# A change to a kernel

A Trainium2 kernel in raw Bass for eight cores. Each change is traced through the code before it is run; then its result is given, and at the end why.

## The inputs

From the reference program:

~~~python
D_MODEL = 2048
BATCH = 4
SEQ = 2048
DEPTH = 1
N_META = 16
S5_WIDTH = 1024
S5_GROUP = 16
S5_GROUPS = S5_WIDTH // S5_GROUP
S5_STATE = 64
N_DIR = 2
CONV_WIDTH = 1024
CONV_K = 3
FFN_HIDDEN = ((math.ceil(8 * D_MODEL / 3) + 255) // 256) * 256
IN_COLS = S5_WIDTH + 3 * CONV_WIDTH + 2 * D_MODEL
RMS_EPS = 1e-6
DT_MIN = 1e-3
DT_MAX = 1e-1
LAM_RE_MAX = -1e-4
kernel_name = 'hybrid_s5_shortconv_gated_encoder_block'
def setup_inputs(seed: int = 0) -> dict:
    key = jax.random.key(seed)
    ks = jax.random.split(key, 32)
    f32 = jnp.float32
    G, P, Q = S5_GROUPS, S5_STATE, S5_GROUP
    def nrm(k, shape, scale):
        return jax.random.normal(k, shape, f32) * scale
    x = nrm(ks[0], (BATCH, SEQ, D_MODEL), 1.0)
    meta = nrm(ks[1], (N_META, D_MODEL), 1.0)
    g_mix_pre = 1.0 + nrm(ks[2], (DEPTH, D_MODEL), 0.02)
    g_mix_post = 1.0 + nrm(ks[3], (DEPTH, D_MODEL), 0.02)
    g_ffn_pre = 1.0 + nrm(ks[4], (DEPTH, D_MODEL), 0.02)
    g_ffn_post = 1.0 + nrm(ks[5], (DEPTH, D_MODEL), 0.02)
    w_in = nrm(ks[6], (DEPTH, D_MODEL, IN_COLS), D_MODEL ** -0.5)
    gate_b = nrm(ks[7], (DEPTH, 2 * D_MODEL), 0.01)
    n_idx = jnp.arange(P, dtype=f32)
    lam_re = -0.5 + nrm(ks[8], (DEPTH, N_DIR, G, P), 0.01)
    lam_im = math.pi * n_idx + nrm(ks[9], (DEPTH, N_DIR, G, P), 0.01)
    log_dt = jax.random.uniform(ks[10], (DEPTH, N_DIR, G), f32,
                                math.log(DT_MIN), math.log(DT_MAX))
    b_re = nrm(ks[11], (DEPTH, N_DIR, G, P, Q), (2.0 * Q) ** -0.5)
    b_im = nrm(ks[12], (DEPTH, N_DIR, G, P, Q), (2.0 * Q) ** -0.5)
    c_re = nrm(ks[13], (DEPTH, N_DIR, G, Q, P), (2.0 * P) ** -0.5)
    c_im = nrm(ks[14], (DEPTH, N_DIR, G, Q, P), (2.0 * P) ** -0.5)
    d_skip = nrm(ks[15], (DEPTH, S5_WIDTH), 1.0)
    w_glu = nrm(ks[16], (DEPTH, S5_WIDTH, S5_WIDTH), S5_WIDTH ** -0.5)
    b_glu = nrm(ks[17], (DEPTH, S5_WIDTH), 0.01)
    w_s_up = nrm(ks[18], (DEPTH, S5_WIDTH, D_MODEL), S5_WIDTH ** -0.5)
    conv_w = nrm(ks[19], (DEPTH, CONV_K, CONV_WIDTH), CONV_K ** -0.5)
    conv_b = nrm(ks[20], (DEPTH, CONV_WIDTH), 0.01)
    w_c_up = nrm(ks[21], (DEPTH, CONV_WIDTH, D_MODEL), CONV_WIDTH ** -0.5)
    w_o = nrm(ks[22], (DEPTH, D_MODEL, D_MODEL), D_MODEL ** -0.5)
    w_ffn_in = nrm(ks[23], (DEPTH, D_MODEL, 2 * FFN_HIDDEN), D_MODEL ** -0.5)
    w_ffn_out = nrm(ks[24], (DEPTH, FFN_HIDDEN, D_MODEL), FFN_HIDDEN ** -0.5)
    return {'x': x, 'meta': meta, 'g_mix_pre': g_mix_pre, 'g_mix_post': g_mix_post,
            'g_ffn_pre': g_ffn_pre, 'g_ffn_post': g_ffn_post, 'w_in': w_in, 'gate_b': gate_b,
            'lam_re': lam_re, 'lam_im': lam_im, 'log_dt': log_dt, 'b_re': b_re, 'b_im': b_im,
            'c_re': c_re, 'c_im': c_im, 'd_skip': d_skip, 'w_glu': w_glu, 'b_glu': b_glu,
            'w_s_up': w_s_up, 'conv_w': conv_w, 'conv_b': conv_b, 'w_c_up': w_c_up,
            'w_o': w_o, 'w_ffn_in': w_ffn_in, 'w_ffn_out': w_ffn_out}
~~~

## The kernel

This version passes the check below. Parts that the changes do not touch are left out, as marked.

~~~python
import math
from contextlib import ExitStack
import numpy as np
import ml_dtypes
import concourse.bass as bass
import concourse.mybir as mybir
from concourse.ap import AP
from concourse.bass_utils import run_bass_kernel_spmd
F32 = mybir.dt.float32
BF16 = mybir.dt.bfloat16
I32 = mybir.dt.int32
ALU = mybir.AluOpType
AF = mybir.ActivationFunctionType
D = 2048
NTOK = 1024
NROW = 2080
NCH = 260
FFN = 5632
NFC = FFN // 128
TWO_PI = 2.0 * math.pi
SIN_S = 1.0 - 1e-5
MAGIC = 1.5 * 2.0 ** 23
NCORES = 8
LO = 16512
HI = 229376
NPOS = (130, 258)
HELD = (0, 2, 4)
LATE = (6, 8, 12, 14)
EARLY = (1, 3, 5, 7, 9, 10, 11, 13, 15)
TABLE_SET = {AF.Sqrt: "sqrt", AF.Exp: "exp", AF.Gelu_apprx_tanh: "gelu", AF.Sin: "silu", AF.Tanh: "silu", AF.Silu: "silu"}
def mk(v, dims, off=0):
    return AP(v.tensor, v.offset + off, [list(v.ap[0])] + [list(d) for d in dims])
class Op:
    def __init__(self, idx, eng, fns, cost, deps, prio, dma, slot, table, lag):
        self.idx, self.eng, self.fns, self.cost, self.deps = idx, eng, fns, cost, deps
        self.prio, self.dma, self.slot, self.table, self.lag = prio, dma, slot, table, lag
        self.is_output = False
class Sched:
    ENG = ("pe", "act", "dve", "pool", "sp")
    DMA_RATE = 330e3
    PIECE = 8
    BASE = {"A": 0, "S": 100000, "M": 300000}
    BASE_D = {"pe": 200000, "act": 50000, "dve": 50000, "pool": 50000, "sp": 50000}
    def __init__(self, nc, stack):
        self.nc, self.stack = nc, stack
        self.eng = {"pe": nc.tensor, "act": nc.scalar, "dve": nc.vector, "pool": nc.gpsimd, "sp": nc.sync}
        self.ops = []
        self.last_w, self.readers, self.seen = {}, {}, set()
        self.inherit, self.touch, self.tiles = {}, {}, []
        self.stream = "A"
        self.sub = None
    def tile(self, name, shape, dtype, addr):
        nbytes = int(np.prod(shape[1:])) * (2 if dtype == BF16 else 4)
        lo, hi = addr, addr + nbytes
        assert LO + hi <= HI, ("SBUF overflow", name, hi)
        assert name not in self.touch, name
        self.inherit[name] = [n for (n, a, b) in self.tiles if a < hi and lo < b]
        self.touch[name] = set()
        self.tiles.append((name, lo, hi))
        return self.nc.alloc_sbuf_tensor_at(name, list(shape), dtype, offset=LO + addr)
    def add(self, eng, fns, cost, reads, writes, dma=None, slot=None, table=None, lag=0.0, early=0):
        idx = len(self.ops)
        deps = set()
        for k in list(reads) + list(writes):
            tn = k[0] if isinstance(k, tuple) else k
            if k not in self.seen:
                self.seen.add(k)
                for n in self.inherit.get(tn, ()):
                    deps |= self.touch[n]
            if tn in self.touch:
                self.touch[tn].add(idx)
        for k in reads:
            if k in self.last_w:
                deps.add(self.last_w[k])
            if isinstance(k, tuple) and k[0] == "ps":
                for r in self.readers.get(k, ()):
                    if self.ops[r].eng != eng:
                        deps.add(r)
        for k in writes:
            rd = self.readers.get(k, ())
            deps.update(rd)
            if k in self.last_w and not rd:
                deps.add(self.last_w[k])
        for k in reads:
            self.readers.setdefault(k, []).append(idx)
        for k in writes:
            self.last_w[k] = idx
            self.readers[k] = []
        base = self.BASE_D[eng] if self.stream == "D" else self.BASE[self.stream]
        if eng == "pe" and self.stream == "S":
            base = -50000
        prio = ((base + self.sub if self.sub is not None else base) - early, idx)
        self.ops.append(Op(idx, eng, fns, cost, deps, prio, dma, slot, table, lag))
        return self.ops[-1]
    def order(self):
# ... lines 96 to 98 left out
        for o in self.ops:
            left[o.idx] = len(o.deps)
            for d in o.deps:
                users[d].append(o.idx)
        ready = {e: [] for e in self.ENG}
        at = [0.0] * n
        end = [0.0] * n
        for o in self.ops:
            if left[o.idx] == 0:
                ready[o.eng].append(o.idx)
        free = {e: 0.0 for e in self.ENG}
        dma_free = 0.0
        table = None
        out = []
        self.start_at = at
        while len(out) < n:
            best = None
            for e in self.ENG:
                if not ready[e]:
                    continue
                t = max(free[e], min(at[i] for i in ready[e]))
                i = min((i for i in ready[e] if at[i] <= t + 0.09), key=lambda i: self.ops[i].prio)
                t = max(t, at[i])
                if best is None or t < best[0]:
                    best = (t, i, e)
            t, i, e = best
            o = self.ops[i]
            ready[e].remove(i)
            cost = o.cost
            if o.table is not None and o.table != table:
                cost += 1.3
                table = o.table
            free[e] = t + cost
            if o.dma is not None:
                s = max(t + cost, dma_free)
                dma_free = s + o.dma / self.DMA_RATE
# ... lines 135 to 137 left out
            at[i] = t
            out.append(i)
            for u in users[i]:
                left[u] -= 1
                lat = 0.25 if self.ops[u].eng != e else 0.0 if e == "pe" else 0.08
                at[u] = max(at[u], end[i] + lat + self.ops[u].lag)
                if left[u] == 0:
                    ready[self.ops[u].eng].append(u)
        self.model_end = max(end)
        return out
    def emit(self):
        seq = self.order()
        sem = {e: self.stack.enter_context(self.nc.semaphore("s_" + e)) for e in self.ENG}
# ... lines 151 to 154 left out
        def wait(e, src, val):
            if src == e and e == "pe":
                return
            if src not in cnt:
                val = dcnt[src]
            if known[e].get(src, 0) >= val:
                return
            known[e][src] = val
            self.eng[e].wait_ge(sem[src] if src in cnt else dsem[src], val)
        for i in seq:
# ... lines 165 to 172 left out
            if o.dma is not None:
                if o.slot not in dsem:
                    dsem[o.slot] = self.stack.enter_context(self.nc.semaphore("d_" + o.slot))
# ... lines 176 to 188 left out
        self.n_sems = len(dsem) + len(cnt)
    def dma(self, q, out, in_, nbytes, slot, reads=(), writes=(), is_output=False, lag=0.0):
        o = self.add(q, [lambda e: e.dma_start(out=out, in_=in_)], 1.0 if q == "pool" else 0.4, reads, writes, dma=nbytes, slot=slot, lag=lag)
        o.is_output = is_output
    def mms(self, items, reads, writes, lag=0.0):
        def one(o, l, r, st, sp):
            return lambda e: e.matmul(o, lhsT=l, rhs=r, start=st, stop=sp)
        n = self.PIECE if self.stream == "D" else len(items)
        for i in range(0, len(items), n):
            part = items[i:i + n]
            self.add("pe", [one(*it[:5]) for it in part], sum(max(0.025, it[5] / 2400.0 + 0.0025) for it in part), reads, writes, lag=lag)
    def transposes(self, items, reads, writes, early=100000):
        def one(o, i, idn):
            return lambda e: e.transpose(out=o, in_=i, identity=idn)
        self.add("pe", [one(*it) for it in items], 0.08 * len(items), reads, writes, early=early)
    def act(self, out, in_, func, n, reads, writes, bias=0.0, scale=1.0, accum=None):
        ap = (not isinstance(bias, float)) + (not isinstance(scale, float))
        cost = 0.19 + 0.09 * ap + n / 1200.0 + (0.19 if accum is not None else 0.0)
        kw = {} if accum is None else {"accum_out": accum}
        if func == AF.Copy and isinstance(scale, float) and scale == 1.0:
            fn = lambda e: e.copy(out=out, in_=in_)
        elif isinstance(bias, float) and bias == 0.0:
            fn = lambda e: e.activation(out=out, in_=in_, func=func, scale=scale, **kw)
        else:
            fn = lambda e: e.activation(out=out, in_=in_, func=func, bias=bias, scale=scale, **kw)
        self.add("act", [fn], cost, reads, writes, table=TABLE_SET.get(func))
    def tt(self, out, a, b, op, n, reads, writes, f=1.0):
        self.add("dve", [lambda e: e.tensor_tensor(out=out, in0=a, in1=b, op=op)], (n * f + 151) / 960.0, reads, writes)
    def stt(self, out, in0, scalar, in1, op0, op1, n, reads, writes):
        self.add("dve", [lambda e: e.scalar_tensor_tensor(out=out, in0=in0, scalar=scalar, in1=in1, op0=op0, op1=op1)],
                 (n + 151) / 960.0, reads, writes)
    def ts(self, out, in0, s1, s2, op0, op1, n, reads, writes, f=0.5):
        if s2 is None:
            fn = lambda e: e.tensor_scalar(out=out, in0=in0, scalar1=s1, scalar2=None, op0=op0)
        else:
            fn = lambda e: e.tensor_scalar(out=out, in0=in0, scalar1=s1, scalar2=s2, op0=op0, op1=op1)
        self.add("dve", [fn], (n * f + 151) / 960.0, reads, writes)
    def scan(self, out, d0, d1, n, reads, writes):
        self.add("dve", [lambda e: e.tensor_tensor_scan(out=out, data0=d0, data1=d1, initial=0.0, op0=ALU.mult, op1=ALU.add)],
                 (2 * n + 151) / 960.0, reads, writes)
    def copy(self, out, in_, n, reads, writes, f=1.0):
        self.add("dve", [lambda e: e.tensor_copy(out=out, in_=in_)], (n * f + 151) / 960.0, reads, writes)
    def memset(self, out, val, reads, writes):
        self.add("dve", [lambda e: e.memset(out, val)], 0.07, reads, writes)
    def fill(self, out, val, reads, writes):
        self.add("pool", [lambda e: e.memset(out, val)], 0.15, reads, writes)
    def recip(self, out, in_, reads, writes):
        self.add("dve", [lambda e: e.reciprocal(out=out, in_=in_)], 0.17, reads, writes)
    def rsum(self, out, in_, reads, writes):
        self.add("dve", [lambda e: e.tensor_reduce(out=out, in_=in_, axis=mybir.AxisListType.X, op=ALU.add)], 0.17, reads, writes)
def build_nc():
    nc = bass.Bass("TRN2", target_bir_lowering=False)
    with ExitStack() as stack:
        S = Sched(nc, stack)
        _program(nc, S)
        S.emit()
    print("model", round(S.model_end, 1), "us,", S.n_sems, "semaphores")
    return nc
def _program(nc, S):
    def din(name, shape, dt=F32):
        return nc.dram_tensor(name, list(shape), dt, kind="ExternalInput").ap()
    def scratch(name, shape, dt):
        return nc.dram_tensor(name, list(shape), dt, kind="Internal").ap()
    xseq = din("xseq", [NROW, D])
# ... lines 253 to 258 left out
    gains_d = din("gains", [4, 128, D])
# ... lines 260 to 266 left out
    out_d = nc.dram_tensor("out", [NTOK, D], F32, kind="ExternalOutput").ap()
# ... lines 268 to 270 left out
    gs_d = scratch("gs_d", [16, 128, NTOK], F32)
    hs_d = scratch("hs_d", [NTOK, D], F32)
    ps = [nc.alloc_psum_tensor("ps%d" % i, [128, 512], F32) for i in range(8)]
    pools = {"s": [0, 1, 2, 3], "a": [4, 5], "t": [6, 7], "d": [4, 5, 6, 7], "all": list(range(8))}
    rr = {"s": 0, "a": 0, "t": 0, "d": 0, "all": 0}
    def bank(p):
        i = pools[p][rr[p] % len(pools[p])]
        rr[p] += 1
        return ps[i], ("ps", i)
    def flat(ap):
        n = len(ap.ap) - 1
        names = "abcdef"[:n]
        return ap.rearrange("p " + " ".join(names) + " -> p (" + " ".join(names) + ")")
    cb = S.tile("cb", [128, 464], BF16, 0)
    kpos = S.tile("kpos", [128, 260], F32, 928)
    vecs = S.tile("vecs", [128, 136], F32, 1984)
    hb = S.tile("hb", [128, 40], F32, 2528)
    small = S.tile("small", [128, 64], F32, 2688)
# ... lines 289 to 292 left out
    V_GB, V_BGLU, V_CW, V_CB, V_DSK = 0, 32, 40, 64, 72
    hT = S.tile("hT", [128, 16, 1026], BF16, 3072)
    XIN = [S.tile("xin%d" % i, [128, D], F32, a) for i, a in enumerate((35904, 44096, 52288, 197248))]
    xslot = lambda i: i if i < 4 else (i - 4) % 3
    gpre = S.tile("gpre", [128, D], F32, 60480)
    XS = [S.tile("xs%d" % i, [128, D], BF16, 68672 + 4096 * i) for i in range(2)]
    slot_of = lambda i: (0, 1, 4, 5)[i % 4] if i < 9 else i % 2 if i < 14 else i % 4
    wus = S.tile("wus", [128, 8, 16, 128], BF16, 76864)
    XSE = [S.tile("xs%d" % (4 + i), [128, D], BF16, 109632 + 4096 * i) for i in range(2)]
    XS = dict(enumerate(XS + [None, None] + XSE))
    hTf = S.tile("hTf", [128, 16, 512], BF16, 109632)
    ubuf = S.tile("ubuf", [128, 8, 8, 130], BF16, 126016)
    uedge = S.tile("uedge", [128, 8, 32], BF16, 142656)
    hTe = S.tile("hTe", [128, 16, 32], BF16, 143168)
    tiles = [("own", t) for t in range(6)] + [("edge", 0)] + [("own", t) for t in range(6, 8)] + [("far", t) for t in range(8)]
    def load_x(i):
        kind, t = tiles[i]
        xb, key = XIN[xslot(i)], ("xin%d" % xslot(i),)
        slot = "xin%d" % xslot(i)
        if kind == "edge":
            S.dma("sp", xb[0:16, :], xseq[0:16, :], 131072, slot, writes=[key + (0,)])
            S.dma("sp", xb[16:32, :], xseq[NROW - 16:NROW, :], 131072, slot, writes=[key + (1,)])
        else:
            r0 = 16 + 128 * t + (1024 if kind == "far" else 0)
            for h in range(2 if i == 3 else 1):
                c = slice(1024 * h, 1024 * h + 1024) if i == 3 else slice(0, D)
                S.dma("sp", xb[:, c], xseq[r0:r0 + 128, c], 524288 if i == 3 else 1048576, slot + "h" * h, writes=[key + (h,)] if i == 3 else [key + (0,), key + (1,)])
    g96 = S.tile("g96", [128, 128], F32, 208320)
    gpt = S.tile("gpt", [128, 128], BF16, 208832)
    expo = S.tile("expo", [128, 18 * 64], F32, 159808)
    lam = S.tile("lam_s", [128, 192], F32, 207552)
# ... lines 324 to 330 left out
    GP = [("gpt", q) for q in range(3)]
# ... lines 332 to 343 left out
    GPRE = [("gpre", w) for w in range(4)]
# ... lines 345 to 349 left out
    def norm(i):
        kind, t = tiles[i]
        P = 32 if kind == "edge" else 128
        xb, xk = XIN[xslot(i)], [("xin%d" % xslot(i), 0), ("xin%d" % xslot(i), 1)]
# ... lines 354 to 362 left out
        S.act(sc, sc, AF.Sqrt, 1, [ck], [ck], bias=1e-6, scale=1.0 / D)
# ... lines 364 to 396 left out
    def uproj(src, keys, j0, nj, far):
        off = 0 if far else 2
        for m in range(8):
            pb, pk = bank("a")
            w = 128 * nj
            S.mms([(pb[:, 0:w], wus[:, m, k, :], src[:, k, :], k == 0, k == 15, w) for k in range(16)],
                  [("wus", m)] + keys, [pk])
            S.act(ubuf[:, m, j0:j0 + nj, off:off + 128], pb[:, 0:w].rearrange("p (j n) -> p j n", j=nj), AF.Copy, w,
                  [pk], [("ubuf", m, j0 // 2 + q) for q in range(nj // 2)])
            if j0 + nj == 8:
                uout(m, far)
    def uout(m, far):
        S.dma("act", u_d[far, m], flat(ubuf[:, m, :, :]), 266240, "uo%d%d" % (far, m), reads=[("ubuf", m, q) for q in range(5)],
              writes=[("u_d", m, far)])
    def uedge_copy(far):
        src = mk(uedge[:], [[32, 8], [1, 8], [8, 2]], off=16 * far)
        dst = mk(ubuf[:], [[1040, 8], [130, 8], [1, 2]], off=128 * far)
        S.copy(dst, src, 128, ["uedge"], [("ubuf", m, 4) for m in range(8)])
# ... lines 415 to 440 left out
    S.stream = "S"
    for (dst, src, n, name) in ((lam, lam_d, 98304, "lam_s"), (vecs, vecs_d, 69632, "vecs"), (kpos, cf_d, 133120, "kpos")):
        S.dma("sp", dst[:], src, n, name, reads=[("small", 5)], writes=[name])
    tbK = S.tile("tbK", [128, 2, 18 * 64], F32, 146496)
    wtab = S.tile("wtab", [128, 2, 8 * 64], F32, 155712)
    sm = S.tile("sm", [128, 12, 64], F32, 208320)
    TT = [S.tile("tt%d" % i, [128, 18 * 64], F32, 172672 + 4608 * i) for i in range(6)]
    qi = S.tile("qi", [128, 18 * 64], I32, 172672 + 4608 * 6)
# ... lines 449 to 452 left out
    LRE, LIM, LDT = lam[:, 0:64], lam[:, 64:128], lam[:, 128:192]
    (s_lr, s_dt, s_ldt, s_th, s_zr, s_zi, s_den, s_t1, s_t2, s_t3, s_rho, s_phi) = range(12)
    def sv(i):
        return sm[:, i, :]
    def sk(i):
        return ("sm", i)
    NT = 18 * 64
    def range_reduce(r, x, q, n, keys):
        rk, xk, qk = keys
        S.ts(q, x, 1.0 / TWO_PI, None, ALU.mult, None, n, [xk], [qk])
        S.stt(r, q, -TWO_PI, x, ALU.mult, ALU.add, n, [qk, xk], [rk])
# ... lines 464 to 470 left out
    K_ = ["tt%d" % i for i in range(6)]
# ... lines 472 to 475 left out
    S.act(SS, T1, AF.Sin, NT, [K_[4]], [K_[2]], scale=SIN_S)
    S.act(T2, T1, AF.Abs, NT, [K_[4]], [K_[5]])
    S.act(CC, T2, AF.Sin, NT, [K_[5], ("small", 63)], [K_[3]], bias=halfpi, scale=-SIN_S)
    ARE, AIM = tbK[:, 0, :], tbK[:, 1, :]
# ... lines 480 to 500 left out
    WR, WI = wtab[:, 0, :], wtab[:, 1, :]
# ... lines 502 to 507 left out
    ASUM, WSUM = ARE[:, 512:1024], AIM[:, 512:1024]
# ... lines 509 to 515 left out
    S.stream = "A"
    for i in range(2, 4):
        XS[i] = S.tile("xs%d" % i, [128, D], BF16, 189056 + 4096 * i)
    for i in range(7, len(tiles)):
        stage_a(i)
    S.stream = "S"
    PT = S.tile("ptmp", [128, 2, 1024], F32, 159808)
    Wt = S.tile("Wt", [128, 2, 8, 128], BF16, 168000)
    M1 = [S.tile("M1_%d" % i, [128, 2, 8, 128], BF16, 172672 + 4096 * i) for i in range(2)]
    Mst = [S.tile("Mst%d" % i, [128, 2, 2, 4, 128], BF16, 180864 + 4096 * i) for i in range(2)]
    Vst = [S.tile("Vst%d" % i, [128, 2, 2, 4, 128], BF16, 189056 + 4096 * i) for i in range(2)]
    tA = S.tile("trA", [128, 1032], F32, 197248)
    tB = S.tile("trB", [128, 1032], F32, 201376)
    bsum = S.tile("bsum", [128, 2, 128], F32, 211392)
    PB = [S.tile("pB0", [128, 4, 128], F32, 205504), S.tile("pB1", [128, 4, 128], F32, 144192)]
    def prep1(b):
        p = b % 2
        pB, pk = PB[p], "pB%d" % p
# ... lines 534 to 542 left out
        BR, BI, CR, CI = range(4)
# ... lines 544 to 548 left out
        cs = lambda i: mk(bsum[:, i, :], [[16, 8], [0, 8], [1, 16]])
# ... lines 550 to 559 left out
    def prep2(b):
        p = b % 2
        WK = [("Wt", 0), ("Wt", 1)]
        MK = [("M1_%d" % p, 0), ("M1_%d" % p, 1)]
# ... lines 564 to 591 left out
    UB = [S.tile("Ub%d" % i, [128, 8, NCH], BF16, 57408 + 4160 * i) for i in range(2)]
    Xt = S.tile("Xt", [128, 2064], F32, 82112)
    Pt = S.tile("Pt", [128, 2064], F32, 82112 + 8256)
    Qt = S.tile("Qt", [128, 2064], F32, 82112 + 16512)
    CO = [S.tile("CO0", [128, 520], F32, 106880), S.tile("CO1", [128, 1032], F32, 108960)]
    SN = [S.tile("SN0", [128, 1040], F32, 113088), S.tile("SN1", [128, 2064], F32, 117248)]
    RH = [S.tile("RH0", [128, 520], F32, 125504), S.tile("RH1", [128, 1032], F32, 127584)]
    Gt = S.tile("Gt", [128, 2, 2, 4, 128], BF16, 131712)
    yt = S.tile("yt", [128, 8, 128], F32, 135808)
    GO = [S.tile("go%d" % i, [128, 8, 128], BF16, 139904 + 2048 * i) for i in range(2)]
    def load_u(b):
        ub = UB[b % 2]
        for far in range(2):
            for j in range(8):
                src = u_d[far, b].rearrange("(g c) (j n) -> j c g n", g=8, j=8)[j]
                S.dma("sp", ub[16 * j:16 * j + 16, :, 130 * far:130 * far + 130], src, 33280, "ub%d%d" % (far, b % 2), reads=[("u_d", b, far)],
                      writes=[("Ub%d" % (b % 2), j, far)])
    def ukeys(b):
        return [("Ub%d" % (b % 2), j, far) for j in range(8) for far in range(2)]
    def trig(b, d):
        NP = NPOS[d]
        W = 4 * NP
# ... lines 614 to 616 left out
        TK = [("trA", gq) for gq in range(4)]
# ... lines 618 to 626 left out
    def scan_stage(b, d):
        p = b % 2
        NP = NPOS[d]
        W = 4 * NP
# ... lines 631 to 643 left out
        XK = [("Xt", ri, gq) for ri in range(2) for gq in range(4)]
        PK = [("Pt", 0), ("Pt", 1)]
        SK = [("SN%d" % d, 0), ("SN%d" % d, 1)]
# ... lines 647 to 655 left out
        cs = mk(CO[d][:], [[0, 2], [NP, 4], [1, 128]], off=k0)
# ... lines 657 to 662 left out
    def out_stage(b):
# ... lines 664 to 669 left out
        for d in range(2):
# ... lines 671 to 676 left out
            for gq in range(4):
                for ri in range(2):
                    for hh in range(2):
# ... lines 680 to 683 left out
                        items.append((o(hh, gq), M1[p][r0:r1, ri, 4 * d + gq, :], g, False, d == 1 and ri == 1 and gq == 3, 64))
            S.mms(items, (ukeys(b) + [("Mst%d" % p, dd, hh) for dd in range(2) for hh in range(2)] if d == 0 else [])
                  + [("M1_%d" % p, 0), ("M1_%d" % p, 1), ("Gt", d)], [bs[0][1], bs[1][1]])
        for hh in range(2):
            v = flat(yt[:, 4 * hh:4 * hh + 4, :])
            S.tt(v, v, bs[hh][0][:], ALU.add, 512, [("yt", hh), bs[hh][1]], [("yt", hh)])
        go, gk = GO[b % 2], "go%d" % (b % 2)
        S.act(flat(go[:]), flat(yt[:]), AF.Gelu_apprx_tanh, 1024, [("yt", 0), ("yt", 1)], [gk])
        S.dma("act" if b == 7 else "sp", g_d[b], flat(go[:]), 262144, gk, reads=[gk], writes=[("g_d", b)])
    S.sub = 0
    prep1(0)
    prep2(0)
    S.sub = 9
# ... lines 697 to 699 left out
    for b in range(8):
        S.sub = 10 * (b + 1)
# ... lines 702 to 708 left out
        if b + 2 < 8:
            S.sub = 10 * (b + 1) + 15
            prep1(b + 2)
            prep2(b + 2)
    S.sub = None
    S.stream = "D"
    WR_ = [S.tile("wr%d" % i, [128, 16, 128], BF16, 35904 + 4096 * i) for i in range(3)]
    xcs = S.tile("xcs", [128, 1280], F32, 48192)
    vv = S.tile("vv", [128, NTOK], F32, 53312)
    cv = S.tile("cv", [128, 8, NTOK], BF16, 65728)
    ring = [0]
    def wload(src, k=16):
        i = ring[0] % 3
        ring[0] += 1
        S.dma("pool", flat(WR_[i][:, 0:k, :]), src, k * 65536, "wr%d" % i, writes=[("wr%d" % i,)])
        return WR_[i], ("wr%d" % i,)
    HT = [("hT", t, h) for t in range(8) for h in range(2)]
    HALO = [("hT", 8), ("hT", 9)]
    S3 = [(0, 342), (342, 684), (684, 1026)]
    def xmap(lo, hi):
        if hi <= 1024:
            return [(lo, hi)]
        return [(lo, 1024), (1024, 1026)]
    for j in range(8):
        for s in (0, 2):
            wb, wk = wload(w_in[8 + 8 * s + j])
            for (lo, hi) in S3:
                pb, pk = bank("d")
                S.mms([(pb[:, 0:hi - lo], wb[:, k, :], hT[:, k, lo:hi], k == 0, k == 15, hi - lo) for k in range(16)],
                      [wk] + HT + HALO, [pk])
                for (a, z) in xmap(lo, hi):
                    src, n = pb[:, a - lo:z - lo], z - a
                    dst = xcs[:, a + 128:z + 128] if a < 1024 else mk(xcs[:], [[1279, 2]])
                    key = ("xcs", lo, a)
                    if s == 0:
                        S.act(dst, src, AF.Copy, n, [pk], [key])
                    else:
                        S.tt(dst, dst, src, ALU.mult, n, [pk, key], [key])
        ZK = [("xcs", lo, a) for (lo, hi) in S3 for (a, z) in xmap(lo, hi)]
        S.act(xcs[:, 1:128], xcs[:, 1024:1151], AF.Copy, 127, ZK, [("xcs", "lo")])
        S.act(xcs[:, 1152:1279], xcs[:, 129:256], AF.Copy, 127, ZK, [("xcs", "hi")])
        ZK += [("xcs", "lo"), ("xcs", "hi")]
        w0, w1, w2 = [vecs[:, V_CW + 8 * q + j:V_CW + 8 * q + j + 1] for q in range(3)]
        cbias = vecs[:, V_CB + j:V_CB + j + 1]
        wb, wk = wload(w_in[16 + j])
        S.act(vv[:], xcs[:, 128:1152], AF.Identity, NTOK, ZK + ["vecs"], ["vv"], bias=cbias, scale=w1)
        S.stt(vv[:], xcs[:, 0:1024], w0, vv[:], ALU.mult, ALU.add, NTOK, ZK + ["vv", "vecs"], ["vv"])
        S.stt(vv[:], xcs[:, 256:1280], w2, vv[:], ALU.mult, ALU.add, NTOK, ZK + ["vv", "vecs"], ["vv"])
        for blk in range(2):
            cs = slice(512 * blk, 512 * blk + 512)
            pb, pk = bank("d")
            S.mms([(pb[:, 0:512], wb[:, k, :], hT[:, k, cs], k == 0, k == 15, 512) for k in range(16)], [wk] + HT, [pk])
            S.tt(cv[:, j, cs], pb[:], vv[:, cs], ALU.mult, 512, [pk, "vv"], [("cv", j, blk)])
    CV = [[("cv", j, blk) for j in range(8)] for blk in range(2)]
    TC = [S.tile("tc%d" % i, [128, 512], F32, 48192 + 2048 * i) for i in range(2)]
    YS = [S.tile("ys%d" % i, [128, 512], F32, 52352 + 2048 * i) for i in range(2)]
    KEEP = list(zip(TC + YS, ("tc0", "tc1", "ys0", "ys1")))
    for m in range(16):
        wc, wck = wload(w_c_up[m], 8)
        wg, wgk = wload(w_in[48 + m])
        for blk in range(2):
            cs = slice(512 * blk, 512 * blk + 512)
            pc, pck = bank("d")
            S.mms([(pc[:], wc[:, k, :], cv[:, k, cs], k == 0, k == 7, 512) for k in range(8)], [wck] + CV[blk], [pck])
            pg, pgk = bank("d")
            S.mms([(pg[:], wg[:, k, :], hT[:, k, cs], k == 0, k == 15, 512) for k in range(16)], [wgk] + HT, [pgk])
            kt, kk = KEEP[(2 * m + blk) % 4]
            S.act(kt[:], pg[:], AF.Tanh, 512, [pgk, "hb"], [kk], bias=hb[:, 16 + m:17 + m], scale=0.5)
            S.stt(kt[:], kt[:], 1.0, pc[:], ALU.add, ALU.mult, 512, [kk, pck], [kk])
            S.dma("sp", yc_d[m][:, cs], kt[:], 262144, kk, reads=[kk], writes=[("yc_d", m, blk)], lag=2.0)
    for e, m in enumerate(EARLY):
        wg, wgk = wload(w_in[32 + m])
        for blk in range(2):
            cs = slice(512 * blk, 512 * blk + 512)
            pg, pgk = bank("d")
            S.mms([(pg[:], wg[:, k, :], hT[:, k, cs], k == 0, k == 15, 512) for k in range(16)], [wgk] + HT, [pgk])
            kt, kk = KEEP[(2 * e + blk) % 4]
            S.act(kt[:], pg[:], AF.Tanh, 512, [pgk, "hb"], [kk], bias=hb[:, m:m + 1], scale=0.5)
            S.dma("sp", gs_d[m][:, cs], kt[:], 262144, kk, reads=[kk], writes=[("gs_d", m, blk)], lag=2.0)
    HOLD = [S.tile("hold%d" % i, [128, 512], F32, 65728 + 2048 * i if i < 4 else 207040 + 2048 * (i - 4)) for i in range(6)]
    for h, m in enumerate(HELD):
        wg, wgk = wload(w_in[32 + m])
        for blk in range(2):
            cs = slice(512 * blk, 512 * blk + 512)
            pg, pgk = bank("d")
            S.mms([(pg[:], wg[:, k, :], hT[:, k, cs], k == 0, k == 15, 512) for k in range(16)], [wgk] + HT, [pgk])
            S.act(HOLD[2 * h + blk][:], pg[:], AF.Tanh, 512, [pgk, "hb"], ["hold%d" % (2 * h + blk)], bias=hb[:, m:m + 1], scale=0.5)
    S.stream = "M"
    wgl = S.tile("wgl", [128, 8, 1024], BF16, 144000)
    for kq in range(4):
        S.dma("pool", flat(wgl[:, 2 * kq:2 * kq + 2, :]), w_glu[:, 2048 * kq:2048 * kq + 2048], 1048576, "wgl%d" % kq,
              reads=[("gs_d", EARLY[kq + 2], 0)], writes=[("wgl", kq)])
    gT = S.tile("gT", [128, 8, 8, 128], BF16, 160384)
    for b in range(8):
        for g8 in range(8):
            src = g_d[b].rearrange("(i c) (g n) -> g c i n", i=8, g=8)[g8]
            q = "sp" if b < 7 else ("sp", "act", "pool")[g8 % 3]
            S.dma(q, gT[16 * g8:16 * g8 + 16, b, :, :], src, 32768, "gT%d%s" % (b, q), reads=[("g_d", b)], writes=[("gT", b, g8)])
    GK = [("gT", b, g8) for b in range(8) for g8 in range(8)]
    g3 = S.tile("g3", [128, 8, NTOK], BF16, 180416)
    YR = [S.tile("yr%d" % i, [128, 512], F32, 196800 + 2048 * i) for i in range(5)]
    WS = [S.tile("ws%d" % i, [128, 8, 128], BF16, 35904 + 2048 * i) for i in range(5)]
    WG = [S.tile("wg%d" % i, [128, 16, 128], BF16, 46144 + 4096 * i) for i in range(2)]
    TS = [S.tile("tsm%d" % i, [128, 512], F32, 54336 + 2048 * i) for i in range(4)]
    mgd = S.tile("mgd", [128, 16, NTOK], BF16, 82112)
    GS = [S.tile("gs%d" % i, [128, NTOK], F32, 164032 + 4096 * i) for i in range(2)]
    gT2 = gT[:].rearrange("p b i n -> p b (i n)")
    WK = [("wgl", kq) for kq in range(4)]
    def glu(m, blk, pb, pk, ks):
        S.mms([(pb[:], wgl[:, k, 128 * m:128 * m + 128], gT2[:, k, 512 * blk:512 * blk + 512], k == 0, k == 7, 512) for k in ks],
              WK + [("gT", k, g8) for k in ks for g8 in range(8)], [pk])
    first = {}
    for q, i in enumerate((4, 5, 6, 7, 0, 1, 2, 3)):
        first[q] = (ps[i], ("ps", i))
        glu(q // 2, q % 2, *first[q], range(6))
    for m in range(8):
        for blk in range(2):
# ... lines 826 to 832 left out
            S.act(TS[ti][:], pb[:], AF.Tanh, 512, [pk, "hb"], ["tsm%d" % ti], bias=hb[:, 32 + m:33 + m], scale=0.5)
            S.stt(g3[:, m, 512 * blk:512 * blk + 512], TS[ti][:], 1.0, gT2[:, m, 512 * blk:512 * blk + 512], ALU.add, ALU.mult, 512,
                  ["tsm%d" % ti] + GK, [("g3", m, blk)])
    G3 = [("g3", m, blk) for m in range(8) for blk in range(2)]
    for m in range(16):
        wi, gi = m % 5, LATE.index(m) % 2 if m in LATE else 0
        late = [("gT", 7, g8) for g8 in range(8)]
        S.dma("pool", flat(WS[wi][:]), w_s_up[m], 524288, "ws%d" % wi, reads=late if 2 <= m < 5 else [], writes=["ws%d" % wi])
        if m in EARLY:
            ei = EARLY.index(m) % 2
            gs, gk = GS[ei], ("gs%d" % ei,)
            S.dma("sp", gs[:], gs_d[m], 524288, "gs%d" % ei, reads=[("gs_d", m, 0), ("gs_d", m, 1)], writes=[gk])
        elif m in LATE:
            S.dma("pool", flat(WG[gi][:]), w_in[32 + m], 1048576, "wg%d" % gi, reads=late if m in LATE[:2] else [], writes=["wg%d" % gi])
        for blk in range(2):
            yi = (2 * m + blk) % 5
            S.dma("sp", YR[yi][:], yc_d[m][:, 512 * blk:512 * blk + 512], 262144, "yr%d" % yi, reads=[("yc_d", m, blk)], writes=["yr%d" % yi])
        for blk in range(2):
            cs = slice(512 * blk, 512 * blk + 512)
            ti = (2 * m + blk) % 4
            t, tk = TS[ti], "tsm%d" % ti
            if m in EARLY:
                src, sk_ = gs[:, cs], gk
            elif m in HELD:
                hi = 2 * HELD.index(m) + blk
                src, sk_ = HOLD[hi][:], "hold%d" % hi
            else:
                pg, pgk = bank("all")
                S.mms([(pg[:], WG[gi][:, k, :], hT[:, k, cs], k == 0, k == 15, 512) for k in range(16)], ["wg%d" % gi] + HT, [pgk])
                S.act(t[:], pg[:], AF.Tanh, 512, [pgk, "hb"], [tk], bias=hb[:, m:m + 1], scale=0.5)
                src, sk_ = t[:], tk
            pc, pck = bank("all")
            S.mms([(pc[:], WS[wi][:, k, :], g3[:, k, cs], k == 0, k == 7, 512) for k in range(8)], ["ws%d" % wi] + G3, [pck])
            S.stt(t[:], src, 1.0, pc[:], ALU.add, ALU.mult, 512, [sk_, pck], [tk])
            yi = (2 * m + blk) % 5
            S.stt(mgd[:, m, cs], t[:], 0.5, YR[yi][:], ALU.mult, ALU.add, 512, [tk, "yr%d" % yi], [("mgd", m, blk)])
    at_wo = lambda q: (73920, 78016, 65728, 69824)[q] if q < 4 else 114880 + 4096 * (q - 4)
    WO = [S.tile("wo%d" % q, [128, 4, 512], BF16, at_wo(q)) for q in range(16)]
    for nb in range(4):
        for kq in range(4):
            q = 4 * nb + kq
            after = ([("gs_d", EARLY[-3 + min(kq, 1)], 1)], [("g3", kq, 0)], [("mgd", 12 + kq, 0)], [("mgd", 15, 1)])[nb]
            S.dma("pool", flat(WO[q][:]), w_o[nb][:, 2048 * kq:2048 * kq + 2048], 1048576, "wo%d" % q, reads=after, writes=["wo%d" % q])
    gpost = S.tile("gpost", [128, D], F32, 164032)
    gfpre = S.tile("gfpre", [128, D], F32, 172224)
    S.dma("sp", gpost[:], gains_d[1], 1048576, "gpost", writes=["gpost"])
    S.dma("sp", gfpre[:], gains_d[2], 1048576, "gfpre", reads=[("mgd", 15, 0)], writes=["gfpre"])
    OS = [S.tile("os%d" % i, [128, D], F32, a) for i, a in enumerate((180416, 188608, 56384, 35904, 44096))]
    xr = S.tile("xr", [128, D], F32, 196800)
    XG = [S.tile("xg%d" % i, [128, D], BF16, a) for i, a in enumerate((204992, 52288))]
    hN = S.tile("hN", [128, 16, NTOK], BF16, 3072)
    ssq = S.tile("ssq", [128, 48], F32, 209088)
    sg = S.tile("sg", [128, 32], F32, 209280)
    sqo = S.tile("sqo", [128, 512], BF16, 209408)
    def rnorm(dst, dk, src, srck, bias):
        S.act(dst, src, AF.Sqrt, 1, srck, [dk], bias=bias, scale=1.0 / D)
        S.recip(dst, dst, [dk], [dk])
    def project(t, nb):
        os_, ok = OS[t % 5], "os%d" % (t % 5)
        pb, pk = bank("all")
        S.mms([(pb[:], mgd[:, k, 128 * t:128 * t + 128], WO[4 * nb + k // 4][:, k % 4, :], k == 0, k == 15, 512) for k in range(16)],
              ["wo%d" % (4 * nb + kq) for kq in range(4)] + [("mgd", m, t // 4) for m in range(16)], [pk])
        S.act(sqo[:], pb[:], AF.Square, 512, [pk], ["sqo", ("ssq", t, nb)], accum=ssq[:, 4 * t + nb:4 * t + nb + 1])
        S.tt(os_[:, 512 * nb:512 * nb + 512], pb[:], gpost[:, 512 * nb:512 * nb + 512], ALU.mult, 512, [pk, "gpost"], [(ok, nb)])
    def load_r(t):
        for h in range(2):
            hc = slice(1024 * h, 1024 * h + 1024)
            S.dma("sp", xr[:, hc], xseq[16 + 128 * t:144 + 128 * t, hc], 524288, "xr%d" % h, writes=[("xr", h)])
    load_r(0)
    def finish(t):
        os_, ok = OS[t % 5], "os%d" % (t % 5)
        xg, xk = XG[(t + 1) % 2], "xg%d" % ((t + 1) % 2)
        OK = [(ok, nb) for nb in range(4)]
        r1, r1k = sg[:, 2 * t:2 * t + 1], ("sg", 2 * t)
        r2, r2k = sg[:, 2 * t + 1:2 * t + 2], ("sg", 2 * t + 1)
        S.rsum(r1, ssq[:, 4 * t:4 * t + 4], [("ssq", t, nb) for nb in range(4)], [r1k])
        rnorm(r1, r1k, r1, [r1k], 4e-6)
        for h in range(2):
            hc = slice(1024 * h, 1024 * h + 1024)
            S.stt(os_[:, hc], os_[:, hc], r1, xr[:, hc], ALU.mult, ALU.add, 1024, OK[2 * h:2 * h + 2] + [r1k, ("xr", h)], OK[2 * h:2 * h + 2])
        if t + 1 < 8:
            load_r(t + 1)
        S.dma("sp", hs_d[128 * t:128 * t + 128, :], os_[:], 1048576, ok, reads=OK, writes=[("hs_d", t)])
        S.act(xg[:], os_[:], AF.Square, D, OK, [xk, r2k], accum=r2)
        rnorm(r2, r2k, r2, [r2k], 1e-6)
        S.stt(xg[:], os_[:], r2, gfpre[:], ALU.mult, ALU.mult, D, OK + [r2k, "gfpre"], [xk])
        for h in range(2):
            pb, pk = bank("all")
            pv = pb[:].bitcast(BF16)
            S.transposes([(pv[:, k * 128:(k + 1) * 128], xg[:, (8 * h + k) * 128:(8 * h + k + 1) * 128], identb) for k in range(8)],
                         [xk, "cb"], [pk], early=0)
            src = pv.rearrange("p (a b) -> p a b", a=8)
            dst = hN[:, 8 * h:8 * h + 8, 128 * t:128 * t + 128]
            if h == 0:
                S.act(dst, src, AF.Copy, 1024, [pk], [("hN", t, h)])
            else:
                S.copy(dst, src, 1024, [pk], [("hN", t, h)], f=0.5)
    for nb in range(4):
        for t in range(5):
            project(t, nb)
    for t in range(8):
        if t >= 3 and t + 2 < 8:
            for nb in range(4):
                project(t + 2, nb)
        finish(t)
    WF = [S.tile("wf%d" % i, [128, 16, 128], BF16, 35904 + 4096 * i) for i in range(5)]
    SG = [S.tile("sgt%d" % i, [128, 512], F32, 56384 + 2048 * i) for i in range(4)]
    agr = S.tile("agr", [128, NFC, NTOK], BF16, 64576)
    fr = [0]
    def fload(src):
        i = fr[0] % 5
        fr[0] += 1
        S.dma("pool", flat(WF[i][:]), src, 1048576, "wf%d" % i, writes=[("wf%d" % i,)])
        return WF[i], ("wf%d" % i,)
    HN = [[("hN", t, h) for t in range(4 * blk, 4 * blk + 4) for h in range(2)] for blk in range(2)]
    for mi in range(NFC):
        wg, wgk = fload(w_fi[mi])
        wu, wuk = fload(w_fi[NFC + mi])
        for blk in range(2):
            cs = slice(512 * blk, 512 * blk + 512)
            pg, pgk = bank("all")
            S.mms([(pg[:], wg[:, k, :], hN[:, k, cs], k == 0, k == 15, 512) for k in range(16)], [wgk] + HN[blk], [pgk])
            pu, puk = bank("all")
            S.mms([(pu[:], wu[:, k, :], hN[:, k, cs], k == 0, k == 15, 512) for k in range(16)], [wuk] + HN[blk], [puk])
            ti = (2 * mi + blk) % 4
            S.act(SG[ti][:], pg[:], AF.Silu, 512, [pgk], ["sgt%d" % ti])
            S.tt(agr[:, mi, cs], pu[:], SG[ti][:], ALU.mult, 512, [puk, "sgt%d" % ti], [("agr", mi, blk)])
    WFO = [S.tile("wfo%d" % i, [128, 11, 512], BF16, 154688 + 11264 * i) for i in range(4)]
    gp2a = S.tile("gp2a", [128, 1536], F32, 199744)
    gp2b = S.tile("gp2b", [128, 512], F32, 205888)
    S.dma("sp", gp2a[:], gains_d[3][:, 0:1536], 786432, "gp2a", writes=["gp2a"])
    S.dma("sp", gp2b[:], gains_d[3][:, 1536:2048], 262144, "gp2b", writes=["gp2b"])
    facc = S.tile("facc", [128, 8, 1536], F32, 3072)
    HSA = [S.tile("hsa0", [128, 1536], F32, 52224), None]
    HSB = [S.tile("hsb0", [128, 512], F32, 58368), S.tile("hsb1", [128, 512], F32, 209280)]
    STG = [S.tile("stg%d" % i, [128, 512], F32, 60416 + 2048 * i) for i in range(2)]
    fs = S.tile("fs", [128, 48], F32, 208000)
    sqj = S.tile("sqj", [128, 512], BF16, 208256)
    def evac(t, nb, pb, pk):
        S.act(sqj[:], pb[:], AF.Square, 512, [pk], ["sqj", ("fs", t, nb)], accum=fs[:, 4 * t + nb:4 * t + nb + 1])
        if nb < 3:
            S.tt(facc[:, t, 512 * nb:512 * nb + 512], pb[:], gp2a[:, 512 * nb:512 * nb + 512], ALU.mult, 512, [pk, "gp2a"], [("facc", t, nb)])
        else:
            S.tt(STG[t % 2][:], pb[:], gp2b[:], ALU.mult, 512, [pk, "gp2b"], ["stg%d" % (t % 2)])
    def fomm(t, kc, pb, pk):
        S.mms([(pb[:], agr[:, 11 * kc + k, 128 * t:128 * t + 128], WFO[kc][:, k, :], kc == 0 and k == 0, kc == 3 and k == 10, 512)
               for k in range(11)], [("wfo%d" % kc,)] + [("agr", 11 * kc + k, t // 4) for k in range(11)], [pk])
    for nb in range(4):
        for kc in range(4):
            S.dma("pool", flat(WFO[kc][:]), w_fo[4 * kc + nb], 11 * 262144, "wfo%d" % kc,
                  reads=[("agr", 14 + 6 * kc, 0)] if nb == 0 else [], writes=[("wfo%d" % kc,)])
            if nb == 3:
                continue
            if kc == 0:
                bs = [(ps[t], ("ps", t)) for t in range(8)]
            for t in range(8):
                fomm(t, kc, *bs[t])
                if kc == 3:
                    evac(t, nb, *bs[t])
    HSA[1] = S.tile("hsa1", [128, 1536], F32, 199744)
    def load_h(t):
        i = t % 2
        S.dma("sp", HSA[i][:], hs_d[128 * t:128 * t + 128, 0:1536], 786432, "hsa%d" % i, reads=[("hs_d", t)], writes=["hsa%d" % i])
        S.dma("sp", HSB[i][:], hs_d[128 * t:128 * t + 128, 1536:2048], 262144, "hsb%d" % i, reads=[("hs_d", t)], writes=["hsb%d" % i])
    load_h(0)
    load_h(1)
    for t in range(8):
        i = t % 2
        pb, pk = ps[t], ("ps", t)
# ... lines 1002 to 1004 left out
        r, rk = fs[:, 32 + t:33 + t], ("fs", 32 + t)
        S.rsum(r, fs[:, 4 * t:4 * t + 4], [("fs", t, nb) for nb in range(4)], [rk])
        rnorm(r, rk, r, [rk], 1e-6)
        rows = slice(128 * t, 128 * t + 128)
        for c in range(3 if t == 7 else 1):
            lo, hi = (512 * c, 512 * c + 512) if t == 7 else (0, 1536)
            FK = [("facc", t, nb) for nb in range(lo // 512, hi // 512)]
            S.stt(facc[:, t, lo:hi], facc[:, t, lo:hi], r, HSA[i][:, lo:hi], ALU.mult, ALU.add, hi - lo, FK + [rk, "hsa%d" % i], FK)
            S.dma("act" if c == 1 else "sp", out_d[rows, lo:hi], facc[:, t, lo:hi], 512 * (hi - lo), "out%d" % c, reads=FK, is_output=True)
        sgk, st = "stg%d" % i, STG[i]
        S.stt(st[:], st[:], r, HSB[i][:], ALU.mult, ALU.add, 512, [sgk, rk, "hsb%d" % i], [sgk])
        S.dma("act" if t == 7 else "sp", out_d[rows, 1536:2048], st[:], 262144, "outb%d" % i, reads=[sgk], is_output=True)
        if t + 2 < 8:
            load_h(t + 2)
def _consts():
    r = np.arange(128)
    ii, jj = r[:, None] // 16, r[None, :] // 16
    cb = np.zeros((128, 464), np.float32)
    cb[:, 0:128] = np.eye(128)
    for p in (0, 64, 96):
        cb[p:p + 16, 128:144] = np.eye(16)
    cb[:, 144:208] = np.concatenate([np.eye(64), np.eye(64)], 0)
    cb[:, 208:336] = (jj >= ii)
    cb[:, 336:464] = (ii >= jj)
    cf = np.arange(NCH, dtype=np.float32)
    return np.ascontiguousarray(np.broadcast_to(cf[None, :], (128, NCH))), cb.astype(ml_dtypes.bfloat16)
def _blocks(w, n):
    k, c = w.shape[0] // 128, w.shape[1] // n
    return np.ascontiguousarray(np.asarray(w).reshape(k, 128, c, n).transpose(2, 1, 0, 3)).reshape(c, 128, k * n)
def _core_inputs(inp, b, half, shared):
# ... lines 1035 to 1038 left out
    if half == 0:
        xseq = np.concatenate([meta, perm(x[:1024]), perm(x[1024:]), z16], 0)
        od = (0, 1)
    else:
        xseq = np.concatenate([z16, perm(x[1024:][::-1]), perm(x[:1024][::-1]), meta[::-1]], 0)
        od = (1, 0)
    lam = np.zeros((128, 3, 8, 2, 4), np.float32)
    pB = np.zeros((8, 128, 4, 2, 4, 16), np.float32)
    src = [np.asarray(inp[k])[0] for k in ("lam_re", "lam_im", "log_dt", "b_re", "b_im", "c_re", "c_im")]
# ... lines 1048 to 1059 left out
    def fm(v):
        return np.asarray(v, np.float32).reshape(-1, 128).T
# ... lines 1062 to 1070 left out
    vecs[:, 72:136] = np.tile(np.asarray(inp["d_skip"][0]).reshape(64, 16).T, (8, 1))
# ... lines 1072 to 1074 left out
_NC_CACHE = {}
# ... lines 1076 to 1104 left out
~~~

## The check

Each version is built for the chip and then run in the instruction-level simulator with its race detector on. The run must end, and the outputs must be finite and agree with the reference within bounds. A version can fail by a data race, a semaphore race, a deadlock, NaN or inf, wrong values, a read of memory that it has not written, or a refusal by the build. The simulator fills memory that was never written with NaN and refuses most reads of bytes that still belong to an earlier tile.

## Change 1, to the kernel above

~~~diff
--- before.py
+++ after.py
@@ -49,14 +49,20 @@
         self.inherit, self.touch, self.tiles = {}, {}, []
         self.stream = "A"
         self.sub = None
-    def tile(self, name, shape, dtype, addr):
+    def region(self, name, lo, hi):
+        self.inherit[name] = [n for (n, a, b) in self.tiles if a < hi and lo < b]
+        self.touch[name] = set()
+        self.tiles.append((name, lo, hi))
+    def tile(self, name, shape, dtype, addr, parts=None):
         nbytes = int(np.prod(shape[1:])) * (2 if dtype == BF16 else 4)
         lo, hi = addr, addr + nbytes
         assert LO + hi <= HI, ("SBUF overflow", name, hi)
         assert name not in self.touch, name
-        self.inherit[name] = [n for (n, a, b) in self.tiles if a < hi and lo < b]
-        self.touch[name] = set()
-        self.tiles.append((name, lo, hi))
+        if parts is None:
+            self.region(name, lo, hi)
+        else:
+            for i in range(parts[1]):
+                self.region("%s%d" % (parts[0], i), lo + i * nbytes // parts[1], lo + (i + 1) * nbytes // parts[1])
         return self.nc.alloc_sbuf_tensor_at(name, list(shape), dtype, offset=LO + addr)
     def add(self, eng, fns, cost, reads, writes, dma=None, slot=None, table=None, lag=0.0, early=0):
         idx = len(self.ops)
@@ -810,7 +816,7 @@
     WS = [S.tile("ws%d" % i, [128, 8, 128], BF16, 35904 + 2048 * i) for i in range(5)]
     WG = [S.tile("wg%d" % i, [128, 16, 128], BF16, 46144 + 4096 * i) for i in range(2)]
     TS = [S.tile("tsm%d" % i, [128, 512], F32, 54336 + 2048 * i) for i in range(4)]
-    mgd = S.tile("mgd", [128, 16, NTOK], BF16, 82112)
+    mgd = S.tile("mgd", [128, 8, 16, 128], BF16, 82112, parts=("mg", 8))
     GS = [S.tile("gs%d" % i, [128, NTOK], F32, 164032 + 4096 * i) for i in range(2)]
     gT2 = gT[:].rearrange("p b i n -> p b (i n)")
     WK = [("wgl", kq) for kq in range(4)]
@@ -865,21 +871,23 @@
             S.mms([(pc[:], WS[wi][:, k, :], g3[:, k, cs], k == 0, k == 7, 512) for k in range(8)], ["ws%d" % wi] + G3, [pck])
             S.stt(t[:], src, 1.0, pc[:], ALU.add, ALU.mult, 512, [sk_, pck], [tk])
             yi = (2 * m + blk) % 5
-            S.stt(mgd[:, m, cs], t[:], 0.5, YR[yi][:], ALU.mult, ALU.add, 512, [tk, "yr%d" % yi], [("mgd", m, blk)])
+            four = lambda v: v.rearrange("p (a n) -> p a n", a=4)
+            S.stt(mgd[:, 4 * blk:4 * blk + 4, m, :], four(t[:]), 0.5, four(YR[yi][:]), ALU.mult, ALU.add, 512, [tk, "yr%d" % yi],
+                  [("mg%d" % (4 * blk + i), m) for i in range(4)])
     at_wo = lambda q: (73920, 78016, 65728, 69824)[q] if q < 4 else 114880 + 4096 * (q - 4)
     WO = [S.tile("wo%d" % q, [128, 4, 512], BF16, at_wo(q)) for q in range(16)]
     for nb in range(4):
         for kq in range(4):
             q = 4 * nb + kq
-            after = ([("gs_d", EARLY[-3 + min(kq, 1)], 1)], [("g3", kq, 0)], [("mgd", 12 + kq, 0)], [("mgd", 15, 1)])[nb]
+            after = ([("gs_d", EARLY[-3 + min(kq, 1)], 1)], [("g3", kq, 0)], [("mg0", 12 + kq)], [("mg4", 15)])[nb]
             S.dma("pool", flat(WO[q][:]), w_o[nb][:, 2048 * kq:2048 * kq + 2048], 1048576, "wo%d" % q, reads=after, writes=["wo%d" % q])
     gpost = S.tile("gpost", [128, D], F32, 164032)
     gfpre = S.tile("gfpre", [128, D], F32, 172224)
     S.dma("sp", gpost[:], gains_d[1], 1048576, "gpost", writes=["gpost"])
-    S.dma("sp", gfpre[:], gains_d[2], 1048576, "gfpre", reads=[("mgd", 15, 0)], writes=["gfpre"])
+    S.dma("sp", gfpre[:], gains_d[2], 1048576, "gfpre", reads=[("mg0", 15)], writes=["gfpre"])
     OS = [S.tile("os%d" % i, [128, D], F32, a) for i, a in enumerate((180416, 188608, 56384, 35904, 44096))]
-    xr = S.tile("xr", [128, D], F32, 196800)
-    XG = [S.tile("xg%d" % i, [128, D], BF16, a) for i, a in enumerate((204992, 52288))]
+    XR = [S.tile("xr%d" % i, [128, D], F32, a) for i, a in enumerate((196800, 82112))]
+    XG = [S.tile("xg%d" % i, [128, D], BF16, a) for i, a in enumerate((204992, 52288, 98496))]
     hN = S.tile("hN", [128, 16, NTOK], BF16, 3072)
     ssq = S.tile("ssq", [128, 48], F32, 209088)
     sg = S.tile("sg", [128, 32], F32, 209280)
@@ -888,20 +896,23 @@
         S.act(dst, src, AF.Sqrt, 1, srck, [dk], bias=bias, scale=1.0 / D)
         S.recip(dst, dst, [dk], [dk])
     def project(t, nb):
-        os_, ok = OS[t % 5], "os%d" % (t % 5)
+        oi = 3 if t == 7 else t % 5
+        os_, ok = OS[oi], "os%d" % oi
         pb, pk = bank("all")
-        S.mms([(pb[:], mgd[:, k, 128 * t:128 * t + 128], WO[4 * nb + k // 4][:, k % 4, :], k == 0, k == 15, 512) for k in range(16)],
-              ["wo%d" % (4 * nb + kq) for kq in range(4)] + [("mgd", m, t // 4) for m in range(16)], [pk])
+        S.mms([(pb[:], mgd[:, t, k, :], WO[4 * nb + k // 4][:, k % 4, :], k == 0, k == 15, 512) for k in range(16)],
+              ["wo%d" % (4 * nb + kq) for kq in range(4)] + [("mg%d" % t, m) for m in range(16)], [pk])
         S.act(sqo[:], pb[:], AF.Square, 512, [pk], ["sqo", ("ssq", t, nb)], accum=ssq[:, 4 * t + nb:4 * t + nb + 1])
         S.tt(os_[:, 512 * nb:512 * nb + 512], pb[:], gpost[:, 512 * nb:512 * nb + 512], ALU.mult, 512, [pk, "gpost"], [(ok, nb)])
     def load_r(t):
         for h in range(2):
             hc = slice(1024 * h, 1024 * h + 1024)
-            S.dma("sp", xr[:, hc], xseq[16 + 128 * t:144 + 128 * t, hc], 524288, "xr%d" % h, writes=[("xr", h)])
+            S.dma("sp", XR[t % 2][:, hc], xseq[16 + 128 * t:144 + 128 * t, hc], 524288, "xr%d%d" % (t % 2, h), writes=[("xr%d" % (t % 2), h)])
     load_r(0)
     def finish(t):
-        os_, ok = OS[t % 5], "os%d" % (t % 5)
-        xg, xk = XG[(t + 1) % 2], "xg%d" % ((t + 1) % 2)
+        oi = 3 if t == 7 else t % 5
+        os_, ok = OS[oi], "os%d" % oi
+        xi = (1, 0, 1, 0, 2, 1, 0, 2)[t]
+        xg, xk = XG[xi], "xg%d" % xi
         OK = [(ok, nb) for nb in range(4)]
         r1, r1k = sg[:, 2 * t:2 * t + 1], ("sg", 2 * t)
         r2, r2k = sg[:, 2 * t + 1:2 * t + 2], ("sg", 2 * t + 1)
@@ -909,9 +920,9 @@
         rnorm(r1, r1k, r1, [r1k], 4e-6)
         for h in range(2):
             hc = slice(1024 * h, 1024 * h + 1024)
-            S.stt(os_[:, hc], os_[:, hc], r1, xr[:, hc], ALU.mult, ALU.add, 1024, OK[2 * h:2 * h + 2] + [r1k, ("xr", h)], OK[2 * h:2 * h + 2])
-        if t + 1 < 8:
-            load_r(t + 1)
+            S.stt(os_[:, hc], os_[:, hc], r1, XR[t % 2][:, hc], ALU.mult, ALU.add, 1024, OK[2 * h:2 * h + 2] + [r1k, ("xr%d" % (t % 2), h)], OK[2 * h:2 * h + 2])
+        if t + 2 < 8:
+            load_r(t + 2)
         S.dma("sp", hs_d[128 * t:128 * t + 128, :], os_[:], 1048576, ok, reads=OK, writes=[("hs_d", t)])
         S.act(xg[:], os_[:], AF.Square, D, OK, [xk, r2k], accum=r2)
         rnorm(r2, r2k, r2, [r2k], 1e-6)
@@ -930,19 +941,21 @@
     for nb in range(4):
         for t in range(5):
             project(t, nb)
+    load_r(1)
     for t in range(8):
         if t >= 3 and t + 2 < 8:
             for nb in range(4):
                 project(t + 2, nb)
         finish(t)
-    WF = [S.tile("wf%d" % i, [128, 16, 128], BF16, 35904 + 4096 * i) for i in range(5)]
+    WF = [S.tile("wf%d" % i, [128, 16, 128], BF16, a) for i, a in enumerate((52288, 35904, 40000, 44096, 48192, 90304, 94400, 164032, 168128))]
     SG = [S.tile("sgt%d" % i, [128, 512], F32, 56384 + 2048 * i) for i in range(4)]
     agr = S.tile("agr", [128, NFC, NTOK], BF16, 64576)
     fr = [0]
     def fload(src):
-        i = fr[0] % 5
+        n = fr[0]
+        i = (5, 6, 3, 4, 7, 8)[n] if n < 6 else (n - 6) % 5
         fr[0] += 1
-        S.dma("pool", flat(WF[i][:]), src, 1048576, "wf%d" % i, writes=[("wf%d" % i,)])
+        S.dma("pool", flat(WF[i][:]), src, 1048576, "wf%d" % i, reads=[("hN", 2, 0)] if n < 6 else [], writes=[("wf%d" % i,)])
         return WF[i], ("wf%d" % i,)
     HN = [[("hN", t, h) for t in range(4 * blk, 4 * blk + 4) for h in range(2)] for blk in range(2)]
     for mi in range(NFC):
~~~

### Trace

1. Hunks in order.
   - `region` registers one name with its byte range. `tile(..., parts=)` registers several names for one allocation.
   - `mgd` becomes [128, 8, 16, 128] bf16 at 82112, under names mg0..mg7.
   - The merge `stt` writes `mgd[:, 4*blk:4*blk+4, m, :]` through a 3-D view. The `after` reads and the gfpre read change keys.
   - `xr` becomes XR[0] at 196800 and XR[1] at 82112. XG gains a third buffer at 98496.
   - `project` and `finish` use OS[3] for t=7. XG is chosen by a table, and lhsT becomes `mgd[:, t, k, :]`.
   - `load_r` uses parity buffers and slots xr00..xr11. Its prefetch distance becomes two, with `load_r(1)` after the first projections.
   - WF gets nine buffers at new addresses. `fload` uses (5,6,3,4,7,8) and then a mod-5 cycle, and the first six loads read ("hN",2,0).

2. Do the part ranges match the bytes? nbytes = 8·16·128·2 = 32768, so each part is 4096 bytes. mg0 is 82112..86208, mg1 ..90304, mg2 ..94400, mg3 ..98496, mg4 ..102592, and mg7 ends at 114880. The first free index of the tensor has a stride of 16·128·2 = 4096 bytes, so `mgd[:, t]` is exactly mg{t}. Each region takes its own inherit list and touch set. No printed line still uses the key "mgd", and "mg0".."mg7" clash with no printed tile name.

3. Does the merge write place the right tokens? For blk=0, m=0, column 128a+n of t goes to mgd[a, 0, n]. For blk=1, m=15, it goes to mgd[4+a, 15, n]. The matmul for t reads feature block k and tokens 128t..128t+127, which is the same matrix as `mgd[:, k, 128t:...]` before. `four` gives [128,4,128] for both inputs, equal to the output shape. All operands are SBUF, start at partition 0, and step partitions only in dim 0. The write keys are mg0..mg3 for blk 0 and mg4..mg7 for blk 1, each with m. `project(t)` reads ("mg%d" % t, m) for all 16 m, so all producers are covered.

4. Do the gating reads name existing writers? ("mg0",12+kq), ("mg4",15) and ("mg0",15) were written by m=12..15. All three reads are emitted after the merge loop. These reads also enter touch[mg0] and touch[mg4], which only adds dependencies to later tiles.

5. XR[1] covers 82112..90304, which is mg0 and mg1. Can its load land before the last matmul on them? The tile is created before `project`, but `touch` is consulted when a key is first seen. ("xr1",h) is first seen in `load_r(1)`, emitted after `for nb... for t in range(5): project(t, nb)`. By then touch[mg0] and touch[mg1] hold the four projections of t=0 and t=1, and no later projection uses them. The line `deps |= self.touch[n]` closes it.

6. Parity of XR.
   - `load_r(0)` fills XR[0] and `load_r(1)` fills XR[1]. `finish(0)` reads XR[0], then `load_r(2)` overwrites it. The write of ("xr0",h) depends on its `stt` reader.
   - Middle trip: `finish(3)` reads XR[1] and then loads 5.
   - Last: `finish(5)` loads 7, and `finish(6)` and `finish(7)` load nothing.
   - Each slot has one DMA outstanding, since the next one depends on the reader of the last.

7. XG[2] at 98496..102592 is mg4. Its first use is `finish(4)`, and all `project(4, nb)` calls came before the t loop, so they are inherited. The table gives 1,0,1,0,2,1,0,2. Reuses are t=0,2,5 on xg1, t=1,3,6 on xg0 and t=4,7 on xg2. Each rewrite of xk depends on the transposes that read it. XG[2] ends inside mgd's old space, and neither project 5, 6 nor 7 reads mg4.

8. OS for t=7 is OS[3]. `project(7)` is emitted at loop t=5, while `finish(3)`, the earlier owner, was emitted two trips before. The `tt` writes ("os3", nb), whose readers include the `stt` of xg and the hs_d DMA. Projections 5 and 6 take OS[0] and OS[1], finished at t=0 and 1. `project` and `finish` use the same `oi`. The keys in `OK` follow `ok`.

9. New WF addresses:
   - wf5 90304..94400 is mg2 and wf6 94400..98496 is mg3. Both are untouched by XR[1] (ends 90304) and XG[2] (starts 98496).
   - wf7 and wf8, 164032..172224, are gpost. The last WO ends at 114880+12·4096 = 164032, so there is no overlap.
   - wf0 lies on xg1, wf1 and wf2 on OS[3], wf3 and wf4 on OS[4].

   All fload calls are emitted after `finish(7)`, so the inherited touches are complete. That includes every gpost `tt` in `project`, xg1's last use at t=5, and `finish(7)` on os3. The list scheduler may hoist wf5 ahead of `finish(7)`, but only past operations on other bytes.

10. agr covers 64576..154688 and contains wf5 and wf6. Can an agr write destroy weights still in use? Slice mi sits at 64576+2048·mi, so 90304..98496 is touched by mi=12..16. agr is registered after WF and inherits wf5 and wf6. Key ("agr",12,0) is first seen long after mi=0, the only user of wf5 and wf6. touch then holds both blk matmuls. The earlier slices mi=0 and 1 do not touch these bytes. XR[1] and XG[2] are likewise inherited, with all uses already emitted.

11. Ring order in fload: n=0,1 → 5,6; n=2,3 → 3,4; n=4,5 → 7,8; n=6 → 0, n=7 → 1, n=8 → 2, n=9 → 3. The load at n=9 into wf3 depends on the readers of mi=1. A later trip, n=11, returns to 0 after mi=3. The last, n=87, gives 81%5=1, and n=86 gives 0, so they are distinct. wg and wu never share a buffer. wfo0 (154688..165952) and wfo1 overlap wf7 and wf8; they are registered later and inherit them.

12. SG at 56384..64576 lies on OS[2], whose last owner is now `finish(2)`. This permits early FFN work. HN[0] requires hN tiles 0..3 by key, and blk 1 requires 4..7. The extra read ("hN",2,0) has a writer in `finish(2)`, so the pool wait can be met. hN itself inherits all hT uses.

13. Deadlock or semaphore trouble? Dependencies always point to smaller indices, and `order` emits an operation only when they are scheduled, so the queue order is topological. DMA waits use `dcnt[src]`, the full count so far on a slot. load_h(3) may wait on os3 after DMA 7 is issued, which only waits longer. Parts of emit are left out. Six new slots replace two, with about 130 named slots in all as far as the printed lines show. The Trainium skill's overview gives 256 hardware semaphores per core.

14. PSUM: `bank("all")` still rotates in program order, and ("ps", i) keys order evacuation against the next start=True matmul. No new cross-engine access to a bank appears. The hoisted FFN matmuls take banks after their earlier readers. The Trainium skill's PSUM page asks for bank-level guarding, and the key is the whole bank.

15. Forecast: no fault follows from the changed lines. The riskiest new access is the early weight DMA into wf5 and wf6, inside both the old mgd and the coming agr. The mg2/mg3 touch sets close the first side. The agr inheritance of wf5/wf6 through `deps |= self.touch[n]` closes the other. The version is expected to pass.

Verdict before the run: it passes the check (chance of passing: 92 in 100).

### Result

The version passed the check. It also gave the right result on a Trainium2 chip.

## Why change 1 passed

A near version failed with a data race:

~~~text
RaceCondition: Single-core race (core 0)
WRITE(xr1_169) without proper synchronization with prior op READ(mgd_142) which is PE instruction #4897, but this WRITE is only synchronized with PE instructions through #4896. The current op is SDMA packets on HWDGE queue of SP (qSPDynamicHW) engines 0,1,2,3,4,5,6,7,8,9,10,11,12,13,14,15 (#322 on engine 0).
Prior Instruction I-8864 :  PE Matmult out=[dt.float32@ps0_set:[[512, 128], [1, 512]]] in=[dt.bfloat16@wo0_145_set:[[2048, 128], [1, 512]], dt.bfloat16@mgd_142_set:[[16384, 128], [1, 128]]] start_tensor_calc=True stop_tensor_calc=False tile_size=(128, 128) tile_position=(0, 0) 
[cut]
~~~

From that version to this one:

~~~diff
--- before.py
+++ after.py
@@ -909,5 +909,4 @@
             S.dma("sp", XR[t % 2][:, hc], xseq[16 + 128 * t:144 + 128 * t, hc], 524288, "xr%d%d" % (t % 2, h), writes=[("xr%d" % (t % 2), h)])
     load_r(0)
-    load_r(1)
     def finish(t):
         oi = 3 if t == 7 else t % 5
@@ -943,4 +942,5 @@
         for t in range(5):
             project(t, nb)
+    load_r(1)
     for t in range(8):
         if t >= 3 and t + 2 < 8:
~~~

`tile` only records which older regions overlap. The dependencies are taken in `add`, when a key is first seen: `deps |= self.touch[n]`, with whatever `touch` holds at that moment. `XR[1]` spans 82112..90304, exactly mg0 and mg1, which `project(0, nb)` and `project(1, nb)` read as lhsT. Here `load_r(1)` stands after `for nb in range(4): for t in range(5): project(t, nb)`. At the first sight of ("xr1", h), `touch` therefore holds every matmul on those parts, and projections 5 to 7 read only mg5 to mg7.

The near version called `load_r(1)` straight after `load_r(0)`, before any projection was added. Its load inherited the merge writes but no projection reads. The key was then marked seen, and a matmul reading ("mg0", m) cannot supply the missing edge to an earlier operation. The message shows this: WRITE(xr1_169) against READ(mgd_142), PE #4897, with a start matmul using wo0, while the load is synchronised with PE only through #4896. Moving that one call is the whole difference. The rule comes from the code's `add`, and the message confirms it. `load_r(0)` may stay early because `XR[0]` at 196800 lies outside mgd.

The trace in hindsight. Step 5 decided it: it placed the first sight of ("xr1", h) after the projections and quoted the line that collects their reads. Step 13 is false at "Six new slots replace two": xr00, xr01, xr10, xr11 and wf5 to wf8 are eight new slots for two dropped, a net of six. Its "about 130 named slots" is also off as far as printed lines go: they give 116 DMA slots, 121 semaphores with the five engines, still below the 256 on the core, of which some are reserved. Step 13 leans on `emit` and `order`, which are partly left out. The pass settles the simulator's side of the doubts about the os3 and OS[4] space, the early weight loads and the wait counts; the separate chip run gave the right result.

To carry over. Where a scheduler takes overlap dependencies from a touch set at a key's first use, check, for any prefetch moved onto reused bytes, that every old reader was added before that first use, not merely before the tile's data is needed.
